# A change to a kernel

A Trainium2 kernel in raw Bass. Each change is traced through the code before it is run; then its result is given, and at the end why.

## The inputs

From the reference program:

~~~python
D_MODEL = 1024
BATCH = 1
SEQ = 1024
DEPTH = 2
DEC_BATCH = 8
DEC_SEQ = 8
PAST_LEN = 1024
PAGE_SIZE = 128
HEAD_DIM = 64
A_HEADS = 16
A_KV_HEADS = 4
A_GROUP = A_HEADS // A_KV_HEADS
A_WINDOW = 128
A_Q_W = A_HEADS * HEAD_DIM
A_KV_W = A_KV_HEADS * HEAD_DIM
A_QKV_WIDTH = A_Q_W + 2 * A_KV_W
B_SLOTS = 8
B_PATTERNS = ((128, 1), (512, 4), (2048, 16))
B_N_GROUPS = len(B_PATTERNS)
B_HEADS = B_N_GROUPS * B_SLOTS
B_MAX_WINDOW = max(w for w, _ in B_PATTERNS)
D_FF = -(-8 * D_MODEL // (3 * 256)) * 256
N_A_LAYERS = DEPTH // 2
N_B_LAYERS = DEPTH - N_A_LAYERS
BLOCK = 128
EPS = 1e-6
NEG = -1e30
kernel_name = 'yoco_swa_sink_dilated_decode_step'
_drawn_inputs = setup_inputs
def setup_inputs(seed: int = 0) -> dict:
    key = jax.random.key(seed)
    ks = jax.random.split(key, 18)
    wa = min(A_WINDOW, PAST_LEN)
    wb = min(B_MAX_WINDOW, PAST_LEN)
    def nrm(k, shape, scale=1.0):
        return scale * jax.random.normal(k, shape, jnp.float32)
    return {
        'x_prompt': nrm(ks[0], (BATCH, SEQ, D_MODEL)),
        'x_sample': nrm(ks[1], (DEC_BATCH, DEC_SEQ, D_MODEL)),
        'cache_a_k': nrm(ks[2], (N_A_LAYERS, DEC_BATCH, wa, A_KV_HEADS, HEAD_DIM)),
        'cache_a_v': nrm(ks[3], (N_A_LAYERS, DEC_BATCH, wa, A_KV_HEADS, HEAD_DIM)),
        'cache_b_k': nrm(ks[4], (DEC_BATCH, wb, B_SLOTS, HEAD_DIM)),
        'cache_b_v': nrm(ks[5], (DEC_BATCH, wb, B_SLOTS, HEAD_DIM)),
        'g_attn': 1.0 + nrm(ks[6], (DEPTH, D_MODEL), 0.05),
        'g_ffn': 1.0 + nrm(ks[7], (DEPTH, D_MODEL), 0.05),
        'w_qkv_a': nrm(ks[8], (N_A_LAYERS, D_MODEL, A_QKV_WIDTH), D_MODEL ** -0.5),
        'sinks_a': nrm(ks[9], (N_A_LAYERS, A_HEADS), 0.5),
        'w_o_a': nrm(ks[10], (N_A_LAYERS, A_Q_W, D_MODEL), A_Q_W ** -0.5),
        'g_kv': 1.0 + nrm(ks[11], (D_MODEL,), 0.05),
        'w_kv_s': nrm(ks[12], (D_MODEL, 2 * B_SLOTS * HEAD_DIM), D_MODEL ** -0.5),
        'w_q_b': nrm(ks[13], (N_B_LAYERS, D_MODEL, B_HEADS * HEAD_DIM), D_MODEL ** -0.5),
        'w_o_b': nrm(ks[14], (N_B_LAYERS, B_SLOTS * HEAD_DIM, D_MODEL), (B_SLOTS * HEAD_DIM) ** -0.5),
        'w_gate_up': nrm(ks[15], (DEPTH, D_MODEL, 2 * D_FF), D_MODEL ** -0.5),
        'w_down': nrm(ks[16], (DEPTH, D_FF, D_MODEL), D_FF ** -0.5),
        'g_final': 1.0 + nrm(ks[17], (D_MODEL,), 0.05),
    }
def setup_inputs(seed=0):
    import zlib
    import numpy as np
    out = dict(_drawn_inputs(seed))
    spreads = {}
    factors = {}
    for name, (base, spread) in spreads.items():
        noise = np.random.default_rng([zlib.crc32(name.encode()), seed]).standard_normal(out[name].shape)
        drawn = base * np.exp(spread * noise) if base else spread * noise
        out[name] = __import__('jax').numpy.asarray(drawn.astype(out[name].dtype))
    for name, factor in factors.items():
        out[name] = (out[name] * factor).astype(out[name].dtype)
    return out
~~~

## The kernel

This version passes the check below. Parts that the changes do not touch are left out, as marked.

~~~python
import numpy as np
import concourse.bass as bass
from concourse import mybir
from concourse.alu_op_type import AluOpType as ALU
F32 = mybir.dt.float32
F32R = mybir.dt.float32r
ACT = mybir.ActivationFunctionType
P = 128
DM = 1024
SEQ = 1024
NEWB, NEWT = 8, 8
NEW = NEWB * NEWT
# ... lines 13 to 18 left out
NG = len(PATTERNS)
DFF = -(-8 * DM // (3 * 256)) * 256
FT = DFF // P
# ... lines 22 to 29 left out
HALF = TOK // 2
CHK = HALF // 2
HP = KT // 2
PAIRS = FT // 2
CK = (3, 4, 4)
QP = KT // 2
NB = FT + QP * len(CK)
E7 = 7
# ... lines 38 to 46 left out
        self.first, self.groups, self.count, self.depth, self.order = {}, {}, {}, {}, []
# ... lines 48 to 59 left out
        at = self.order.index(name) + 1
# ... lines 61 to 63 left out
PLAN = Plan()
NI, NROWS = E7 * NB, 2 * NB
ORDER = ("B11", "B21", "T2", "T3", "T1", "B22", "T4")
def wide(n):
# ... lines 68 to 82 stand in the diff
OPERAND_AT = {(c, e, k): i for i, (c, e, k, h) in enumerate(OPERANDS)}
NOP = len(OPERANDS)
PIECE_HOME = {}
for _k in range(HP):
# ... lines 87 to 90 left out
def user_before(i):
    home = OPERANDS[i][3]
    for j in range(i - 1, -1, -1):
        if OPERANDS[j][3] == home:
            return last_of(OPERANDS[j][0]), OPERANDS[j][1]
    for (name, k), h in PIECE_HOME.items():
        if h == home:
            return FT - 1, ORDER.index(name)
    return None
# ... lines 100 to 110 stand in the diff
    ["B110", "B210", "T10", "T20", "T40", "B111", "B211", "T11", "T21", "T41", "B112", "B212", "T12", "T22", "T42",
      "B113", "B213", "T13", "T23", "T30", "T31", "T32", "T33", "B220", "B221", "B222", "B223", "T43"])
# ... lines 113 to 125 left out
def slot_of(y):
    return 2 + y % 2 if y >= NI - 2 else y % 4
# ... lines 128 to 133 left out
def program(nc, t):
    from contextlib import ExitStack
    ctx = ExitStack()
    with ctx:
        base = [16512]
        def at(name, shape, off, dt=F32):
            return nc.alloc_sbuf_tensor_at(name, shape, dt, offset=off)
# ... lines 141 to 163 left out
        R = base[0]
        assert R + 80640 <= 229344, R
        H4 = 4 * HALF
        o_slots = (o_wh, o_wl, o_wh + 4096, o_wl + 4096)
# ... lines 168 to 174 stand in the diff
        US = [at(f"US{q}", [P, TOK], o_hid[q] + W4) for q in range(5)]
        def home_parts(h):
# ... lines 177 to 193 left out
        UB = [at(f"UB{i}", [P, HALF], R + 56576 + H4 * i) for i in range(2)]
# ... lines 195 to 220 left out
        QB = at("QB", [P, 12 * TOK], R)
# ... lines 222 to 256 left out
        S = {n: ctx.enter_context(nc.semaphore("s_" + n)) for n in names}
        xin = [ctx.enter_context(nc.semaphore(f"s_xin{k}")) for k in range(KT)]
# ... lines 259 to 314 left out
        def store_q(n, j, r):
            at = q_at(n // 4, n % 4)
            q = QB[:, at * TOK:at * TOK + SEQ].rearrange("p (r i) -> p r i", r=r)
            for c, w in ((0, 384), (1, 384), (2, 256)):
                src = PS[:, 3 * j + c, 0:w].rearrange("p (i r) -> p r i", r=r)
# ... lines 320 to 347 left out
        def item_done(l, y):
            return S["part"], NI * l + y + 1
# ... lines 350 to 358 left out
        def side(row, e, w):
            return row[:, 0:2 * w * P].rearrange("p (k e n) -> p e k n", e=2, n=P)[:, e]
        def tiles_of(ap, w):
            return ap[:, 0:w * P].rearrange("p (k n) -> p k n", n=P)
        def half(ap, h):
            return ap[:, h * HALF:(h + 1) * HALF]
        def pieced(ap):
            return ap.rearrange("p (c n) -> p c n", c=2)
        ACC = (0, 6, 2, 4)
        ROW_BANKS = (6, 7, 0)
        def acc(a):
            return PS[:, ACC[a]:ACC[a] + 2, 0:CHK]
        def x_half(k, h):
            return XT[:, k * TOK + h * HALF:k * TOK + (h + 1) * HALF]
        def gain_of(l, k):
# ... lines 374 to 380 stand in the diff
        def raw_count(s, j):
# ... lines 382 to 385 left out
        def _(sp):
            def slab(s, j, nk, src):
# ... lines 388 to 390 left out
                sp.dma_start(RAW[:, j, 0:nk * P], src).then_inc(S[f"raw{j}"], 16)
            def slabs(name, w, skip=0, upto=None):
                s0, n, nk = PLAN.first[name], PLAN.count[name], PLAN.depth[name]
                def pair(i):
                    for j in range(2):
                        src = w[2 * i + j] if isinstance(i, int) else w[ds(2 * i + j, 1)].rearrange("a p n -> (a p) n")
# ... lines 397 to 402 left out
            for k in range(2):
                sp.dma_start(XT[:, k * TOK:(k + 1) * TOK], t["xT"][k]).then_inc(xin[k], 16)
            for j in range(2):
                sp.dma_start(RAW[:, j, part_k:], t["w_kA"][j][:, part_k:]).then_inc(S[f"raw{j}"], 16)
            for k in range(2, KT):
                sp.dma_start(XT[:, k * TOK:(k + 1) * TOK], t["xT"][k]).then_inc(xin[k], 16)
# ... lines 409 to 422 left out
            for k in range(KT):
                sp.wait_ge(S["ohi"], k + 1)
                sp.wait_ge(S["olo"], k + 1)
                sp.dma_start(XT[:, k * TOK:(k + 1) * TOK], t["xT"][k]).then_inc(xin[k], 16)
            slabs("oA", t["w_oA"], 1)
            def row_free(l, r):
                if r == 0:
                    sp.wait_ge(S["sa_outlo"] if l == 0 else S["sb_ol"], 4 if l == 0 else 16)
                    sp.wait_ge(S["slab"], PLAN.first[("oA", "oB")[l]] + 1)
                if r in (1, 2):
                    sp.wait_ge(S["wl"], PLAN.end(("oA", "oB")[l]) - (r == 1))
# ... lines 434 to 440 stand in the diff
                home = row_count(l, r)[0]
# ... lines 442 to 448 stand in the diff
                row(l, 2 * n)
                row(l, 2 * n + 1)
# ... lines 451 to 456 left out
            def back(l, mm, kp):
                sp.wait_ge(S["xsp"], 16 * KT * (l + 1))
                all_stored(l, kp)
                for m in (2 * mm, 2 * mm + 1):
                    sp.dma_start(XT[:, m * TOK:(m + 1) * TOK], xsp[l][m]).then_inc(xin[m], 16)
# ... lines 462 to 481 left out
            def load(l, lo, hi):
                for i in range(lo, hi):
# ... lines 484 to 490 stand in the diff
                    all_stored(l, kp)
                    if i >= 3:
                        sp.wait_ge(*operand_ready(l, i - 3))
                    sp.dma_start(BF[h][:], hid[l][kp, e]).then_inc(S[f"bl{i % 3}"], 16)
            def ffn_in(l):
                for r in range(3):
                    row(l, r)
# ... lines 498 to 511 left out
                row(l, 2 * FT + 2)
                load(l, 8, 12)
                row(l, 2 * FT + 3)
                load(l, 12, 28)
                store(l, FT - 1)
                rows(l, FT + 2)
                back(l, 3, PAIRS - 1)
# ... lines 519 to 538 stand in the diff
            slab(s0, 0, KT, t["w_kB"][0])
            sp.wait_ge(S["gwl"], E7 * (NB - 1) + 6)
# ... lines 541 to 608 left out
        def _(pool):
# ... lines 610 to 684 left out
            def sample(b):
                if b >= 2:
                    pool.wait_ge(S["sb_s"], b - 1)
                for kk in range(2):
                    src = QB[64 * kk:64 * kk + 64, :].rearrange("p (a g n) -> p g a n", a=4, g=NG)[:, :, :, SEQ + b * NEWT:SEQ + (b + 1) * NEWT]
                    dst = SQN[b % 2][64 * kk:64 * kk + 64, :, :, 8 * kk:8 * kk + 8]
                    nc.gpsimd.tensor_copy(dst, src).then_inc(S["sb_stage"], 1)
            def add(p, h):
# ... lines 693 to 734 left out
        def _(act):
# ... lines 736 to 815 left out
            def probs_a(p):
# ... lines 817 to 819 left out
                nc.scalar.copy(PA[set_a(p)][:, 1, :], PS[:, bank_a(2 * p + 1), :]).then_inc(S["a_pev1"], 1)
            def out_a(n):
                act.wait_ge(S["a_pv"], 2 * n + 2)
                at = (n // 2) * TOK + 512 * (n % 2)
                nc.scalar.copy(XT[:, at:at + 512], PS[:, 6 + n % 2, :]).then_inc(S["a_out"], 1)
            def out_hi(k):
# ... lines 826 to 830 left out
                nc.scalar.copy(XH[:, k * TOK:k * TOK + SEQ], XT[:, k * TOK:k * TOK + SEQ]).then_inc(S["ohi"], 1)
# ... lines 832 to 852 left out
            for q in range(2):
                act.wait_ge(S["sa_tr"], q + 1)
                nc.scalar.copy(PTA[:, 4 * q:4 * q + 4, :], PS[:, (2, 5)[q], :].rearrange("p (b n) -> p b n", b=4)).then_inc(S["sa_evA"], 1)
            for a in range(2):
                act.wait_ge(S["sa_pv"], a + 1)
                for kk in range(2):
                    src = PS[64 * kk:64 * kk + 64, (2, 5)[a], :].rearrange("p (b k g i) -> p k g b i", b=8, k=2, g=4)[:, kk]
                    dst = XH[64 * kk:64 * kk + 64, 0:KT * TOK].rearrange("p (k n) -> p k n", k=KT)[:, 4 * a:4 * a + 4, SEQ:TOK]
                    nc.scalar.copy(dst.rearrange("p g (b i) -> p g b i", b=8), src).then_inc(S["sa_out"], 1)
# ... lines 862 to 871 left out
            def sum_hi(l, name, kk):
                act.wait_ge(S["tf"], piece_count(PIECES_SUM, l, f"{name}{kk}"))
                if (l, name) == (0, "T4") and kk < HP - 1:
                    act.wait_ge(S["tl"], piece_count(PIECES_LO, l, f"T2{kk}"))
                nc.scalar.copy(TH[f"{name}{kk}"][:], PLAINS[l][f"{name}{kk}"][:]).then_inc(S["th"], 1)
# ... lines 877 to 883 stand in the diff
                if e == 0:
                    act.wait_ge(*row_ready(l, n, 0))
                    src = side(gate, 0, w)
                elif e == 1:
                    src = side(gate, 1, w)
                elif e == 2:
                    act.wait_ge(S["ws"], ws + 3)
                    src = side(gate, 0, w)
                elif e == 3:
                    act.wait_ge(S["ws"], ws + 2)
# ... lines 894 to 900 stand in the diff
                else:
                    act.wait_ge(*row_ready(l, n, 1))
                    src = side(up, 1, w)
                nc.scalar.copy(tiles_of(SLH[slot_of(y)], w), src).then_inc(S["gwh"], 1)
            def operand_hi(l, i):
                h = OPERANDS[i][3]
                act.wait_ge(*operand_ready(l, i))
                nc.scalar.copy(BH[h][:], BF[h][:]).then_inc(S["bh"], 1)
            def operands_at(l, n, place):
                for i in OPERANDS_IN.get((n, place), ()):
                    operand_hi(l, i)
# ... lines 912 to 1000 left out
            def factor_rows(l):
                for c, (a, w) in enumerate(CH):
                    act.wait_ge(S["trow"], 3 * l + c + 1)
                    nc.scalar.copy(RBF[:, a:a + w], PS[:, ROW_BANKS[c], 0:w]).then_inc(S["rb"], 1)
# ... lines 1005 to 1045 left out
            def tile_final(l, n, step):
                act.wait_ge(S["rev"], 10 * dense_block(l, n) + step)
            def high_when(l, m, e):
# ... lines 1049 to 1056 stand in the diff
                    squares(norm, 2 * mm, 0)
                operands_at(l, n, 0)
                act.wait_ge(*item_done(l, y))
                if q == 0:
                    act.wait_ge(S["gm"], 2 * FT * (l + 1))
                else:
                    act.wait_ge(S["rev"], 10 * dense_block(l, n - 1) + 5)
                nc.scalar.copy(pieced(UB[0][:]), acc(0)).then_inc(S["gu_u"], 1)
# ... lines 1065 to 1073 left out
                if tail and l == 1:
                    act.wait_ge(S["sq"], 4 * KT + 2 * mm + 2)
# ... lines 1076 to 1100 left out
                act.wait_ge(*item_done(0, NI - 1))
                split_hi("kB", 1, 1)
                squares(2, 7, 1)
# ... lines 1104 to 1110 stand in the diff
            roots(2, True)
            t_phase("kB", None)
# ... lines 1113 to 1115 left out
            v_phase(act, PLAN.first["vB"], 1, lambda m: VST[:, m, 0:256], True)
# ... lines 1117 to 1130 left out
            def probs_b(c):
# ... lines 1132 to 1134 left out
                nc.scalar.copy(PT[:, 1, :], PS[:, 3, :]).then_inc(S["pev1"], 1)
# ... lines 1136 to 1150 left out
            def sample_keys(b):
# ... lines 1152 to 1154 left out
                nc.scalar.copy(PTS[:, 0:4, :], PS[:, 5, :].rearrange("p (c n) -> p c n", c=4)).then_inc(S["sb_evA"], 1)
                act.wait_ge(S["sb_tr"], 2 * b + 2)
                nc.scalar.copy(PTS[:, 4:6, :], PS[:, 6, 0:256].rearrange("p (c n) -> p c n", c=2)).then_inc(S["sb_evA"], 1)
                nc.scalar.copy(PTS[0:64, 6, :], PS[0:64, 6, 256:384]).then_inc(S["sb_evA"], 1)
# ... lines 1159 to 1164 left out
            def sample_out(b):
                act.wait_ge(S["sb_otr"], b + 1)
                for kk in range(2):
                    src = PS[64 * kk:64 * kk + 64, 7, P:2 * P].rearrange("p (a n) -> p a n", a=4)[:, :, 8 * kk:8 * kk + 8]
# ... lines 1169 to 1233 left out
        def _(dve):
# ... lines 1235 to 1331 left out
                dve.sem_inc(S["turn"], 1)
# ... lines 1333 to 1396 left out
            nc.vector.tensor_tensor(SM[:, 40:48], SM[:, 16:24], SM[:, 32:40], ALU.add).then_inc(S["sa_p"], 1)
# ... lines 1398 to 1405 left out
            for a in range(2):
                for kk in range(2):
                    dve.wait_ge(S["sa_out"], 2 * a + kk + 1)
                    src = PS[64 * kk:64 * kk + 64, (2, 5)[a], :].rearrange("p (b k g i) -> p k g b i", b=8, k=2, g=4)[:, kk]
                    xh, xl = (X[64 * kk:64 * kk + 64, 0:KT * TOK].rearrange("p (k n) -> p k n", k=KT)[:, 4 * a:4 * a + 4, SEQ:TOK]
                              .rearrange("p g (b i) -> p g b i", b=8) for X in (XH, XL))
                    nc.vector.tensor_tensor(xl, src, xh.bitcast(F32), ALU.subtract).then_inc(S["sa_outlo"], 1)
# ... lines 1413 to 1417 left out
            def block_lo(l, name, kk):
                k, h = {"B11": (2 * kk, 0), "B21": (2 * kk + 1, 0), "B22": (2 * kk + 1, 1)}[name]
                dve.wait_ge(S["th"], piece_count(PIECES_HI, l, f"{name}{kk}"))
                nc.vector.scalar_tensor_tensor(TL[f"{name}{kk}"][:], x_half(k, h), gain_of(l, k), TH[f"{name}{kk}"][:].bitcast(F32),
                                               ALU.mult, ALU.subtract).then_inc(S["tl"], 1)
            def sum_of(l, name, kk):
# ... lines 1424 to 1428 left out
                nc.vector.scalar_tensor_tensor(PLAINS[l][f"{name}{kk}"][:], x_half(k, h), gain_of(l, k), PLAINS[l][f"{other}{kk}"][:],
                                               ALU.mult, ALU.subtract).then_inc(S["tf"], 1)
            def sum_lo(l, name, kk):
                dve.wait_ge(S["th"], piece_count(PIECES_HI, l, f"{name}{kk}"))
                nc.vector.tensor_tensor(TL[f"{name}{kk}"][:], PLAINS[l][f"{name}{kk}"][:], TH[f"{name}{kk}"][:].bitcast(F32),
                                        ALU.subtract).then_inc(S["tl"], 1)
# ... lines 1435 to 1455 stand in the diff
                    nc.vector.tensor_tensor(src, src, side(gate, 0, w), ALU.subtract).then_inc(S["ws"], 1)
            def operand_lo(l, i):
                h = OPERANDS[i][3]
                dve.wait_ge(S["bh"], NOP * l + i + 1)
                nc.vector.tensor_tensor(BL[h][:], BF[h][:], BH[h][:].bitcast(F32), ALU.subtract).then_inc(S["bq"], 1)
            def operands_at(l, n, place):
                for i in OPERANDS_IN.get((n, place), ()):
                    operand_lo(l, i)
# ... lines 1464 to 1518 left out
            def output_tiles(l, name, norm):
                s0, nk = PLAN.first[name], PLAN.depth[name]
                for m in range(KT):
# ... lines 1522 to 1525 left out
                    if l == 0:
                        dve.wait_ge(xin[m], 32)
# ... lines 1528 to 1532 left out
                    else:
# ... lines 1534 to 1540 stand in the diff
                F, g = FT * l + f, GS[hidden_slot(f)]
                dve.wait_ge(S["gev"], 7 * F + (1, 6)[h])
                nc.vector.tensor_tensor(half(g, h), half(g, h), half(RBF, h), ALU.mult).then_inc(S["gr"], 1)
            def with_p6(l, f):
                F, g, u = FT * l + f, GS[hidden_slot(f)], US[hidden_slot(f)]
                dve.wait_ge(*item_done(l, E7 * f + 2))
                nc.vector.tensor_tensor(pieced(half(g, 1)), pieced(half(u, 0)), acc(1), ALU.add).then_inc(S["gev"], 1)
            def with_p7(l, f):
                F, g, u = FT * l + f, GS[hidden_slot(f)], US[hidden_slot(f)]
                dve.wait_ge(S["gev"], 7 * F + 2)
                dve.wait_ge(*item_done(l, E7 * f + 3))
                nc.vector.tensor_tensor(pieced(half(u, 0)), pieced(half(g, 1)), acc(3), ALU.add).then_inc(S["gev"], 1)
            def with_p5(l, f):
                F, g, u = FT * l + f, GS[hidden_slot(f)], US[hidden_slot(f)]
                dve.wait_ge(S["gev"], 7 * F + 3)
                dve.wait_ge(*item_done(l, E7 * f + 4))
                nc.vector.tensor_tensor(pieced(half(g, 1)), pieced(half(g, 1)), acc(0), ALU.add).then_inc(S["gev"], 1)
                nc.vector.tensor_tensor(pieced(half(u, 1)), pieced(half(u, 0)), acc(0), ALU.add).then_inc(S["gev"], 1)
            def gate_late(l, f):
                F, g = FT * l + f, GS[hidden_slot(f)]
                dve.wait_ge(S["gev"], 7 * F + 4)
                dve.wait_ge(*item_done(l, E7 * f + 5))
                nc.vector.tensor_tensor(pieced(half(g, 1)), pieced(half(g, 1)), acc(2), ALU.add).then_inc(S["gev"], 1)
# ... lines 1564 to 1567 left out
            def up_late(l, f):
                F, u = FT * l + f, US[hidden_slot(f)]
                dve.wait_ge(S["gev"], 7 * F + 5)
                dve.wait_ge(*item_done(l, E7 * f + 6))
                nc.vector.tensor_tensor(pieced(half(u, 0)), pieced(half(u, 0)), acc(3), ALU.add).then_inc(S["gev"], 1)
# ... lines 1573 to 1580 left out
            def hidden_sums(l, f):
                K, g, u = 4 * (PAIRS * l + f // 2), GS[hidden_slot(f)], US[hidden_slot(f)]
                dve.wait_ge(S["ht"], 2 * (FT * l + f) + 2)
                if f % 2 == 0:
                    nc.vector.tensor_tensor(half(g, 0), half(u, 1), half(u, 0), ALU.subtract).then_inc(S["hs"], 1)
# ... lines 1586 to 1588 left out
                nc.vector.tensor_tensor(half(g, 0), half(u, 1), half(u0, 1), ALU.subtract).then_inc(S["hs"], 1)
                nc.vector.tensor_tensor(half(g, 1), half(u, 1), half(g0, 0), ALU.subtract).then_inc(S["hs"], 1)
                dve.wait_ge(S["hs"], K + 3)
                nc.vector.tensor_tensor(half(g0, 1), half(u, 0), half(g, 1), ALU.subtract).then_inc(S["hs"], 1)
# ... lines 1593 to 1596 left out
            def gate_up(l, f):
# ... lines 1598 to 1646 left out
                operands_at(l, f, 6)
# ... lines 1648 to 1650 left out
                    gate_scaled(l, f, 1)
                    by_rms(l, f, 0)
# ... lines 1653 to 1660 stand in the diff
                def step(k, out, a, b):
# ... lines 1662 to 1668 stand in the diff
                    last_part(l, n - 1)
                prepare(l, y + 3)
                if q == 0:
                    hidden_sums(l, FT - 1)
                operands_at(l, n, 0)
# ... lines 1674 to 1680 stand in the diff
                if tail:
                    add_squares(norm, t0 - 2, 0)
                after(1)
                step(2, pieced(x11), pieced(x11), acc(2))
                if last and l == 0:
                    low(2, 0)
                if not last:
# ... lines 1688 to 1722 left out
                else:
                    prepare(l, y + 8)
                    operands_at(l, n, 5)
                after(5)
                step(9, pieced(x12), pieced(x12), acc(2))
                if not last:
# ... lines 1729 to 1739 stand in the diff
                    dve.wait_ge(S["sqs"], 5 * KT - 2)
                dve.wait_ge(S["tadd"], n - 1)
                total = half(SQS, h)
                nc.vector.tensor_tensor(total, total, half(SQ[:, m % 2, :], h), ALU.add).then_inc(S["tadd"], 1)
# ... lines 1744 to 1750 stand in the diff
                last_part(l, NB - 1)
                if l == 0:
                    low(2, 6)
                    low(2, 7)
                    split_lo(PLAN.first["kB"] + 1, 1, KT)
# ... lines 1756 to 1777 left out
            def scores_b(c):
# ... lines 1779 to 1781 left out
                for e, (U, w) in enumerate(CALLS[c]):
# ... lines 1783 to 1786 left out
                    dve.sem_inc(S["turn"], 1)
# ... lines 1788 to 1861 left out
                dve.sem_inc(S["turn"], 1)
# ... lines 1863 to 1869 left out
                    dve.sem_inc(S["turn"], 1)
# ... lines 1871 to 1880 left out
            def sample_out(b):
                for kk in range(2):
                    dve.wait_ge(S["sb_oh"], 2 * b + kk + 1)
                    src = PS[64 * kk:64 * kk + 64, 7, P:2 * P].rearrange("p (a n) -> p a n", a=4)[:, :, 8 * kk:8 * kk + 8]
# ... lines 1885 to 1915 left out
            def last_product(h, k):
# ... lines 1917 to 1920 left out
                nc.vector.tensor_tensor(y, y, PS[:, b:b + 2, 0:CHK].unsqueeze(1).to_broadcast([P, 2, 2, CHK]), ALU.mult).then_inc(S["yt"], 1)
# ... lines 1922 to 1928 left out
        def _(pe):
            mm = nc.tensor.matmul
            def tiles(x, first=0):
                return lambda k, a, n: x[:, (k + first) * TOK + a:(k + first) * TOK + a + n]
            def slab(s, j, nk, hi, lo, fill, operand, release=False):
# ... lines 1934 to 1936 left out
                for k in range(nk):
                    if operand:
                        operand(k)
                    for n, (w, x) in enumerate(((WH, hi), (WH, lo), (WL, hi))):
                        for c, (a, width) in enumerate(CH):
                            ins = mm(PS[:, 3 * j + c, 0:width], w[:, j, k * P:(k + 1) * P], x(k, a, width),
# ... lines 1943 to 1946 left out
            def t_phase(name, hi, lo, operand, norm=None, columns=False, last=False, release=False):
                s0, n, nk, g0 = PLAN.first[name], PLAN.count[name], PLAN.depth[name], PLAN.groups[name]
# ... lines 1949 to 1955 stand in the diff
                if norm is not None:
                    pair(0)
                loop(pe, 0 if norm is None else 1, n // 2 - last - release, pair)
                if release:
                    pair(n // 2 - 1, True)
                if last:
                    slab(s0 + n - 2, 0, nk, hi, lo, g0 + n // 2 - 1, operand)
            def sums(norm, columns=False):
                pe.wait_ge(S["sqs"], KT * (norm + 1))
                for c, (a, w) in enumerate(CH):
                    if c == 2:
                        pe.wait_ge(S["std"], PLAN_S[norm] + 1)
                    mm(PS[:, 6 + c % 2, 0:w], ONES[:], SQS[:, a:a + w], start=True, stop=True).then_inc(S["sums"], 1)
# ... lines 1969 to 2005 left out
            def sum_chunk(c):
                a, w = CH[c]
                mm(PS[:, 6 + c % 2, 0:w], ONES[:], SQS[:, a:a + w], start=True, stop=True).then_inc(S["sums"], 1)
# ... lines 2009 to 2042 left out
            def dense_a(s, k):
                j, first = s % 2, PLAN.first["qA"]
# ... lines 2045 to 2170 left out
            for j in range(2):
                pe.wait_ge(S["wl"], PLAN.first["oA"] + j + 1)
# ... lines 2173 to 2194 left out
            def operand(l, n, e, k):
# ... lines 2196 to 2200 left out
                c = (n - FT) // QP
                i = OPERAND_AT[c, e, k]
                if (n - FT) % QP == 0:
# ... lines 2204 to 2217 stand in the diff
                pe.wait_ge(S["gev"], 7 * FT * l + 2)
                for m in range(MT):
                    n = min(P, TOK - m * P)
                    ins = mm(PS[0:n, 6, m:m + 1], SQS[:, m * P:m * P + n], ONES[:, 0:1], start=True, stop=True)
# ... lines 2222 to 2231 left out
            def bank_turn(l, n, a):
                if n == 0:
                    for j in ((0,), (), (0, 1), (1,))[a]:
                        pe.wait_ge(S[f"free{j}"], PLAN.groups[("oA", "oB")[l]] + KT // 2)
                elif n <= FT:
                    pe.wait_ge(S["gev"], 7 * (FT * l + n - 1) + (5, 2, 6, 7)[a])
# ... lines 2238 to 2244 stand in the diff
                product(l, n, 0, 0)
                bank_turn(l, n, 2)
                product(l, n, 1, 2)
                bank_turn(l, n, 1)
# ... lines 2249 to 2255 stand in the diff
                if gate:
                    pe.wait_ge(S["gev"], 7 * (FT * l + n) + 1)
                else:
                    pe.wait_ge(S["rev"], 10 * dense_block(l, n) + 2)
                product(l, n, 5, 2)
                if n == 0:
                    factor_rows(l)
                if gate:
                    pe.wait_ge(S["gev"], 7 * (FT * l + n) + 3)
# ... lines 2265 to 2273 stand in the diff
            v_phase(PLAN.first["vB"] + 2, 2, 2, WH2, WL2)
            v_read(3)
# ... lines 2276 to 2414 left out
            def last_rows(h):
                pe.wait_ge(S["trst"], 4 - h)
                for c in range(2):
                    for m in range(3):
                        n = min(P, CHK - m * P)
                        at = 6 * h + 3 * c + m
# ... lines 2421 to 2427 stand in the diff
            last_rows(0)
# ... lines 2429 to 2439 left out
def host_tables():
# ... lines 2441 to 2452 left out
    row = np.arange(P)
# ... lines 2454 to 2541 left out
~~~

## The check

Each version is built for the chip and then run in the instruction-level simulator with its race detector on. The run must end, and the outputs must be finite and agree with the reference within bounds. A version can fail by a data race, a semaphore race, a deadlock, NaN or inf, wrong values, a read of memory that it has not written, or a refusal by the build. The simulator fills memory that was never written with NaN and refuses most reads of bytes that still belong to an earlier tile.

## Change 1, to the kernel above

~~~diff
--- before.py
+++ after.py
@@ -68,15 +68,36 @@
     return HP if n < FT else CK[(n - FT) // QP]
 def last_of(c):
     return FT + QP * c + QP - 1
+DOUBLE = {last_of(c): last_of(c) + 1 for c in range(len(CK) - 1)}
+TOGETHER = ((0, 0), (0, 1), (0, 2), (1, 0), (0, 3), (1, 1), (0, 4), (1, 2), (0, 5), (1, 3), (0, 6), (1, 4), (1, 5), (1, 6))
+def item_order():
+    out = []
+    for n in range(NB):
+        if n in DOUBLE:
+            out += [(n + d, e) for d, e in TOGETHER]
+        elif n - 1 not in DOUBLE:
+            out += [(n, e) for e in range(E7)]
+    return out
+ITEMS = item_order()
+POS = {item: y for y, item in enumerate(ITEMS)}
+SETS = [n for n in range(FT, NB) if n - 1 not in DOUBLE]
+SET_OF = {n: i for i, n in enumerate(SETS)} | {n + 1: SETS.index(n) for n in DOUBLE}
+NSETS = len(SETS)
+def out_pair(n):
+    c, q = divmod(n - FT, QP)
+    return QP - 1 - q if c % 2 else q
+def copy_count(l, n):
+    return (FT + NSETS) * l + (n if n < FT else FT + SET_OF[n]) + 1
 def operand_blocks():
     x, r, s = (lambda *n: [("X", i) for i in n]), (lambda *n: [("R", i) for i in n]), (lambda *n: [("S", i) for i in n])
     first = [(e, k) for e in range(E7) for k in range(3)]
-    home0 = x(*range(12)) + r(1, 2, 4, 5) + x(12, 13, 14, 15) + r(7)
-    second = [(e, k) for e in range(E7) for k in range(4)]
-    home1 = r(8, 10, 11, 0, 3, 6, 9) + s(0, 1) + x(*range(12)) + r(1, 2, 4, 5) + x(12, 13, 14)
-    third = [(0, 0), (4, 0), (4, 1), (4, 2), (4, 3), (5, 0), (5, 1), (5, 2), (5, 3), (0, 1), (0, 2), (0, 3)]
-    third += [(1, k) for k in range(4)] + [(2, k) for k in range(4)] + [(3, k) for k in range(4)] + [(6, k) for k in range(4)]
-    home2 = x(15) + r(7, 8, 10, 11, 0, 3, 6, 9) + x(*range(15)) + r(1, 2, 4, 5)
+    home0 = x(*range(15)) + r(1, 2, 4, 5) + x(15) + r(7)
+    second = [(0, 0), (1, 0)] + [(4, k) for k in range(4)] + [(5, k) for k in range(3)] + [(0, k) for k in (1, 2, 3)]
+    second += [(1, k) for k in (1, 2, 3)] + [(2, k) for k in range(4)] + [(3, k) for k in range(4)] + [(5, 3)] + [(6, k) for k in range(4)]
+    home1 = s(0, 1) + r(8, 10, 11, 0, 3, 6, 9) + x(*range(15)) + r(1, 2, 4, 5)
+    third = [(0, 0), (3, 3)] + [(0, k) for k in (1, 2, 3)] + [(1, k) for k in range(4)] + [(2, k) for k in range(4)]
+    third += [(3, k) for k in range(3)] + [(e, k) for e in (4, 5, 6) for k in range(4)]
+    home2 = x(15) + r(7) + x(*range(14)) + r(8, 10, 11, 0, 3, 6, 9) + x(14) + r(1, 2, 4, 5)
     out = [(0, e, k, h) for (e, k), h in zip(first, home0)] + [(1, e, k, h) for (e, k), h in zip(second, home1)]
     return out + [(2, e, k, h) for (e, k), h in zip(third, home2)]
 OPERANDS = operand_blocks()
@@ -100,11 +121,12 @@
 OPERANDS_IN = {(21, 3): range(0, 3), (21, 4): range(3, 6), (21, 5): range(6, 9), (21, 6): range(9, 12),
                (22, 0): range(12, 14), (22, 1): range(14, 16), (22, 2): range(16, 18), (22, 3): range(18, 21),
                (23, 1): (21,), (23, 2): (22,), (23, 4): (23,), (23, 5): (24,), (24, 1): (25,), (24, 2): (26,), (24, 4): (27,),
-               (24, 5): (28,), (25, 0): (29,), (25, 3): range(30, 32), (25, 4): range(32, 34), (25, 5): range(34, 36),
-               (25, 6): range(36, 38), (26, 0): range(38, 40), (26, 1): range(40, 42), (26, 2): range(42, 44),
-               (26, 3): range(44, 46), (26, 4): range(46, 48), (26, 5): (48,), (27, 2): (49,), (28, 2): (50,),
-               (29, 2): range(51, 53), (29, 3): range(53, 55), (29, 4): range(55, 58), (29, 5): range(58, 61), (29, 6): range(61, 63),
-               (30, 0): range(63, 65), (30, 1): range(65, 67), (30, 2): range(67, 71), (30, 3): range(71, 75), (30, 4): range(75, 77)}
+               (24, 5): (28,), (25, 0): (29,), (25, 2): range(30, 33), (25, 4): range(33, 36), (25, 5): range(36, 39),
+               (25, 6): (39,), (25, 7): range(40, 42), (25, 8): range(42, 44), (25, 9): (44,), (25, 11): range(45, 48),
+               (25, 12): (48,), (27, 2): (49,), (28, 2): (50,), (29, 2): range(51, 54), (29, 3): range(54, 57),
+               (29, 4): range(57, 59), (29, 5): range(59, 61), (29, 6): range(61, 63), (29, 7): range(63, 65),
+               (29, 8): range(65, 67), (29, 9): range(67, 69), (29, 10): range(69, 71), (29, 11): range(71, 73),
+               (29, 12): range(73, 76), (29, 13): (76,)}
 PIECES_LO = (
     ["B220", "T30", "B221", "T31", "B222", "T32", "B110", "B111", "B112", "B113", "B210", "B211", "B212", "T20", "T21",
       "T22", "T10", "T11", "B213", "T23", "T33", "T12", "T13", "B223", "T40", "T41", "T42", "T43"],
@@ -168,7 +190,7 @@
         SLH = [at(f"SLH{q}", [P, HP * P], o_slots[q], F32R) for q in range(4)]
         SLL = [at(f"SLL{q}", [P, HP * P], o_slots[q] + 4 * HP * P, F32R) for q in range(4)]
         ROWS = [at(f"ROW{r}", [P, KT * P], o) for r, o in enumerate((o_raw, o_raw + 4096, R + 69632, R + 52224))]
-        XS = at("XS", [P, HP * P], R + 73728)
+        XS = [at(f"XS{i}", [P, HP * P], R + (73728, 76032)[i]) for i in range(2)]
         o_xt = 16512
         o_hid = [R + 60928] + [o_xt + 2 * W4 * s for s in (3, 0, 1, 2)]
         GS = [at(f"GS{q}", [P, TOK], o_hid[q]) for q in range(5)]
@@ -374,7 +396,7 @@
             n = (1, 4)[l] * KT + k
             return GAIN[:, n:n + 1]
         def dense_block(l, n):
-            return len(CK) * QP * l + n - FT
+            return NSETS * l + SET_OF[n]
         def operand_ready(l, i):
             return S[f"bl{i % 3}"], 16 * ((26 - (i % 3 == 2)) * l + i // 3 + 1)
         NORMED = {0: 0, 2: 1}
@@ -434,7 +456,7 @@
                 if r == 3:
                     sp.wait_ge(S["sqs"], KT * (2 + 2 * l))
                 if r >= 4:
-                    sp.wait_ge(S["gwl"], NI * l + E7 * (r // 2 - 2) + 6 + r % 2)
+                    sp.wait_ge(S["gwl"], NI * l + POS[r // 2 - 2, 5 + r % 2] + 1)
             def row(l, r):
                 row_free(l, r)
                 n, h = r // 2, r % 2
@@ -442,7 +464,7 @@
                 if n < FT:
                     sp.dma_start(ROWS[home][:], t[f"w_gu{l}0"][2 * n + h]).then_inc(S[f"row{home}"], 16)
                 else:
-                    c, mm = (n - FT) // QP, (n - FT) % QP
+                    c, mm = (n - FT) // QP, out_pair(n)
                     a, w = 2 * P * sum(CK[:c]), 2 * P * CK[c]
                     sp.dma_start(ROWS[home][:, 0:w], t[f"w_dn{l}0"][2 * mm + h][:, a:a + w]).then_inc(S[f"row{home}"], 16)
             def rows(l, n):
@@ -484,7 +506,7 @@
                     c, e, k, h = OPERANDS[i]
                     before = user_before(i)
                     if before:
-                        sp.wait_ge(*item_done(l, E7 * before[0] + before[1]))
+                        sp.wait_ge(*item_done(l, POS[before]))
                     else:
                         all_stored(l, PAIRS - 1)
                     kp = sum(CK[:c]) + k
@@ -519,20 +541,26 @@
                 load(l, 28, 30)
                 rows(l, FT + 3)
                 rows(l, FT + 4)
-                load(l, 30, 36)
+                load(l, 30, 42)
                 row(l, 2 * FT + 10)
-                load(l, 36, 39)
+                load(l, 42, 45)
                 row(l, 2 * FT + 11)
-                load(l, 39, 51)
-                for n in (6, 7, 8):
-                    rows(l, FT + n)
-                load(l, 51, 58)
+                load(l, 45, 48)
+                row(l, 2 * FT + 12)
+                load(l, 48, 49)
+                row(l, 2 * FT + 13)
+                load(l, 49, 51)
+                rows(l, FT + 7)
+                rows(l, FT + 8)
+                load(l, 51, 65)
                 row(l, 2 * FT + 18)
-                load(l, 58, 61)
+                load(l, 65, 69)
                 row(l, 2 * FT + 19)
-                load(l, 61, NOP)
-                for n in (10, 11):
-                    rows(l, FT + n)
+                load(l, 69, 73)
+                row(l, 2 * FT + 20)
+                load(l, 73, NOP)
+                row(l, 2 * FT + 21)
+                rows(l, FT + 11)
             ffn_in(0)
             s0 = PLAN.first["kB"]
             sp.wait_ge(S["gwl"], E7 * (NB - 1))
@@ -877,7 +905,7 @@
             def prepare(l, y):
                 if y >= NI:
                     return
-                n, e = divmod(y, E7)
+                n, e = ITEMS[y]
                 w, ws = wide(n), 4 * (NB * l + n)
                 act.wait_ge(*slot_free(l, y))
                 gate, up = row_of(l, n, 0), row_of(l, n, 1)
@@ -894,7 +922,7 @@
                     src = side(up, 0, w)
                 elif e == 4:
                     act.wait_ge(S["ws"], ws + 1)
-                    src = tiles_of(XS, w)
+                    src = tiles_of(XS[n - 1 in DOUBLE], w)
                 elif e == 5:
                     act.wait_ge(S["ws"], ws + 4)
                     src = side(gate, 1, w)
@@ -1049,8 +1077,19 @@
                 act.wait_ge(*item_done(l, E7 * (NB - 1) + e))
                 high(m)
             def down(l, n):
-                y, q = E7 * n, n - FT
+                y, q = POS[n, 0], n - FT
                 norm, mm, tail = 2 + 2 * l, q % QP - 1, n > NB - QP
+                if n in DOUBLE:
+                    for place in range(4):
+                        prepare(l, y + 3 + place)
+                        operands_at(l, n, place)
+                    act.wait_ge(*item_done(l, POS[n + 1, 0]))
+                    act.wait_ge(S["rev"], 10 * dense_block(l, n - 1) + 5)
+                    nc.scalar.copy(pieced(UB[0][:]), acc(0)).then_inc(S["gu_u"], 1)
+                    for place in range(4, 2 * E7):
+                        prepare(l, y + 3 + place)
+                        operands_at(l, n, place)
+                    return
                 prepare(l, y + 3)
                 if tail:
                     tile_final(l, n - 1, 9)
@@ -1104,7 +1143,7 @@
             def ffn(l):
                 for f in range(FT):
                     gate_up(l, f)
-                for n in range(FT, NB):
+                for n in SETS:
                     down(l, n)
             output_tiles(0, "oA", 1)
             ffn(0)
@@ -1435,21 +1474,21 @@
             def prepare(l, y):
                 if y >= NI:
                     return
-                n, e = divmod(y, E7)
+                n, e = ITEMS[y]
                 w, ws = wide(n), 4 * (NB * l + n)
                 dve.wait_ge(S["gwh"], NI * l + y + 1)
                 hi, lo = tiles_of(SLH[slot_of(y)], w).bitcast(F32), tiles_of(SLL[slot_of(y)], w)
                 gate, up = row_of(l, n, 0), row_of(l, n, 1)
-                src = (side(gate, 0, w), side(gate, 1, w), side(gate, 0, w), side(up, 0, w), tiles_of(XS, w), side(gate, 1, w),
+                src = (side(gate, 0, w), side(gate, 1, w), side(gate, 0, w), side(up, 0, w), tiles_of(XS[n - 1 in DOUBLE], w), side(gate, 1, w),
                        side(up, 1, w))[e]
                 nc.vector.tensor_tensor(lo, src, hi, ALU.subtract).then_inc(S["gwl"], 1)
                 if e == 0:
                     dve.wait_ge(*row_ready(l, n, 1))
-                    nc.vector.tensor_tensor(tiles_of(XS, w), side(up, 0, w), side(up, 1, w), ALU.add).then_inc(S["ws"], 1)
+                    nc.vector.tensor_tensor(tiles_of(XS[n - 1 in DOUBLE], w), side(up, 0, w), side(up, 1, w), ALU.add).then_inc(S["ws"], 1)
                     dve.wait_ge(S["ws"], ws + 1)
                     nc.vector.tensor_tensor(side(up, 0, w), side(gate, 0, w), side(up, 0, w), ALU.subtract).then_inc(S["ws"], 1)
                     dve.wait_ge(S["ws"], ws + 2)
-                    nc.vector.tensor_tensor(side(gate, 0, w), tiles_of(XS, w), side(gate, 0, w), ALU.subtract).then_inc(S["ws"], 1)
+                    nc.vector.tensor_tensor(side(gate, 0, w), tiles_of(XS[n - 1 in DOUBLE], w), side(gate, 0, w), ALU.subtract).then_inc(S["ws"], 1)
                 if e == 1:
                     dve.wait_ge(S["ws"], ws + 3)
                     dve.wait_ge(S["gwl"], NI * l + y + 1)
@@ -1534,7 +1573,7 @@
                         operands_second(m)
             def gate_early(l, f):
                 F, g, u = FT * l + f, GS[hidden_slot(f)], US[hidden_slot(f)]
-                dve.wait_ge(S["gu_u"], NB * l + f + 1)
+                dve.wait_ge(S["gu_u"], copy_count(l, f))
                 dve.wait_ge(*item_done(l, E7 * f + 1))
                 nc.vector.tensor_tensor(pieced(half(g, 0)), pieced(half(u, 0)), acc(2), ALU.add).then_inc(S["gev"], 1)
             def gate_scaled(l, f, h):
@@ -1653,8 +1692,8 @@
                 by_rms(l, f, 1)
                 hidden(l, f, 1)
             def down(l, n):
-                y, q, D, last = E7 * n, n - FT, 10 * dense_block(l, n), n == NB - 1
-                t0, t1 = 2 * (q % QP), 2 * (q % QP) + 1
+                y, q, D, last = POS[n, 0], n - FT, 10 * dense_block(l, n), n == NB - 1
+                t0, t1 = 2 * out_pair(n), 2 * out_pair(n) + 1
                 norm, tail = 2 + 2 * l, n > NB - QP
                 x11, x12, x21, x22 = x_half(t0, 0), x_half(t0, 1), x_half(t1, 0), x_half(t1, 1)
                 both = XT[:, t1 * TOK:(t1 + 1) * TOK].rearrange("p (h n) -> p h n", h=2)
@@ -1662,7 +1701,43 @@
                     dve.wait_ge(S["rev"], D + k - 1)
                     nc.vector.tensor_tensor(out, a, b, ALU.add).then_inc(S["rev"], 1)
                 def after(e):
-                    dve.wait_ge(*item_done(l, y + e))
+                    dve.wait_ge(*item_done(l, POS[n + (n in DOUBLE), e]))
+                def place(k):
+                    prepare(l, y + 3 + k)
+                    operands_at(l, n, k)
+                if n in DOUBLE:
+                    last_part(l, n - 1)
+                    for k in range(4):
+                        place(k)
+                    if q < QP:
+                        for m in (t0, t1):
+                            dve.wait_ge(xin[m], (48, 64)[l])
+                    dve.wait_ge(S["gu_u"], copy_count(l, n))
+                    step(1, x11, x11, UB[0][:])
+                    place(4)
+                    place(5)
+                    after(1)
+                    step(2, pieced(x11), pieced(x11), acc(2))
+                    place(6)
+                    place(7)
+                    after(2)
+                    step(3, pieced(UB[0][:]), pieced(UB[0][:]), acc(1))
+                    step(4, x12, x12, UB[0][:])
+                    place(8)
+                    place(9)
+                    after(3)
+                    step(5, pieced(UB[1][:]), pieced(UB[0][:]), acc(3))
+                    step(6, both, both, UB[1][:].unsqueeze(1).to_broadcast([P, 2, HALF]))
+                    place(10)
+                    place(11)
+                    after(4)
+                    step(7, pieced(x12), pieced(x12), acc(0))
+                    step(8, pieced(x22), pieced(x22), acc(0))
+                    place(12)
+                    after(5)
+                    step(9, pieced(x12), pieced(x12), acc(2))
+                    place(13)
+                    return
                 if q == 0:
                     finish(l, FT - 1)
                 else:
@@ -1674,7 +1749,7 @@
                 if q < QP:
                     for m in (t0, t1):
                         dve.wait_ge(xin[m], (48, 64)[l])
-                dve.wait_ge(S["gu_u"], NB * l + n + 1)
+                dve.wait_ge(S["gu_u"], copy_count(l, n))
                 step(1, x11, x11, UB[0][:])
                 prepare(l, y + 4)
                 operands_at(l, n, 1)
@@ -1729,11 +1804,12 @@
                     prepare(l, y + 9)
                     operands_at(l, n, 6)
             def last_part(l, n):
-                D, t1 = 10 * dense_block(l, n), 2 * ((n - FT) % QP) + 1
+                D, t1 = 10 * dense_block(l, n), 2 * out_pair(n) + 1
+                n += n in DOUBLE
                 dve.wait_ge(S["rev"], D + 9)
-                dve.wait_ge(*item_done(l, E7 * n + 6))
+                dve.wait_ge(*item_done(l, POS[n, 6]))
                 x21 = pieced(x_half(t1, 0))
-                nc.vector.tensor_tensor(x21, x21, acc(3), ALU.add).then_inc(S["rev"], 1)
+                nc.vector.tensor_tensor(x21, x21, acc(1 if n - 1 in DOUBLE else 3), ALU.add).then_inc(S["rev"], 1)
             def add_half(m, h, n):
                 dve.wait_ge(S["tsq"], n)
                 if m == 6 and h == 0:
@@ -1744,7 +1820,7 @@
             def ffn(l):
                 for f in range(FT):
                     gate_up(l, f)
-                for n in range(FT, NB):
+                for n in SETS:
                     down(l, n)
                 if l == 1:
                     add_half(6, 1, 3)
@@ -1949,7 +2025,7 @@
                 def pair(i, free=False):
                     for j in range(2):
                         if name == "kB" and isinstance(i, int) and i == 0:
-                            pe.wait_ge(S["rev"], 10 * len(CK) * QP - 1 + j)
+                            pe.wait_ge(S["rev"], 10 * NSETS - 1 + j)
                         slab(s0 + 2 * i + j, j, nk, hi, lo, g0 + i, operand, free and j == 1)
                         if norm is not None and isinstance(i, int) and i + j == 0:
                             sums(norm, columns)
@@ -2204,14 +2280,15 @@
                     pe.wait_ge(S["bq"], NOP * l + i + 1)
                 return BH[OPERANDS[i][3]], BL[OPERANDS[i][3]]
             def product(l, n, e, a):
-                q, w = slot_of(E7 * n + e), wide(n)
-                pe.wait_ge(S["gwl"], NI * l + E7 * n + e + 1)
+                q, w = slot_of(POS[n, e]), wide(n)
+                first, last = n - 1 not in DOUBLE, n not in DOUBLE
+                pe.wait_ge(S["gwl"], NI * l + POS[n, e] + 1)
                 for k in range(w):
                     hi, lo = operand(l, n, e, k)
                     for i, (s, x) in enumerate(((SLH[q], hi), (SLH[q], lo), (SLL[q], hi))):
                         for c in range(2):
                             ins = mm(PS[:, ACC[a] + c, 0:CHK], s[:, k * P:(k + 1) * P], x[:, c * CHK:(c + 1) * CHK],
-                                     start=(k == 0 and i == 0), stop=(k == w - 1 and i == 2))
+                                     start=(first and k == 0 and i == 0), stop=(last and k == w - 1 and i == 2))
                 ins.then_inc(S["part"], 1)
             def column_sums(l):
                 pe.wait_ge(S["sqs"], KT * (2 + 2 * l))
@@ -2238,7 +2315,8 @@
                     if n == 1 and a < 2:
                         pe.wait_ge(S["rb"], PLAN_R[1 + 2 * l] + 3)
                 else:
-                    pe.wait_ge(S["rev"], 10 * dense_block(l, n - 1) + (8, 3, 9, 10)[a])
+                    turn = (8, 10, 9, 5) if n - 2 in DOUBLE else (8, 3, 9, 10)
+                    pe.wait_ge(S["rev"], 10 * dense_block(l, n - 1) + turn[a])
             def seven(l, n):
                 gate = n < FT
                 bank_turn(l, n, 0)
@@ -2249,7 +2327,7 @@
                 product(l, n, 2, 1)
                 bank_turn(l, n, 3)
                 product(l, n, 3, 3)
-                pe.wait_ge(S["gu_u"], NB * l + n + 1)
+                pe.wait_ge(S["gu_u"], copy_count(l, n))
                 product(l, n, 4, 0)
                 if n == 0:
                     column_sums(l)
@@ -2265,9 +2343,37 @@
                 else:
                     pe.wait_ge(S["rev"], 10 * dense_block(l, n) + 5)
                 product(l, n, 6, 3)
+            def both_chunks(l, n):
+                D = 10 * dense_block(l, n)
+                bank_turn(l, n, 0)
+                product(l, n, 0, 0)
+                bank_turn(l, n, 2)
+                product(l, n, 1, 2)
+                bank_turn(l, n, 1)
+                product(l, n, 2, 1)
+                product(l, n + 1, 0, 0)
+                bank_turn(l, n, 3)
+                product(l, n, 3, 3)
+                product(l, n + 1, 1, 2)
+                pe.wait_ge(S["gu_u"], copy_count(l, n))
+                product(l, n, 4, 0)
+                product(l, n + 1, 2, 1)
+                pe.wait_ge(S["rev"], D + 2)
+                product(l, n, 5, 2)
+                product(l, n + 1, 3, 3)
+                pe.wait_ge(S["rev"], D + 3)
+                product(l, n, 6, 1)
+                product(l, n + 1, 4, 0)
+                product(l, n + 1, 5, 2)
+                product(l, n + 1, 6, 1)
             def ffn(l):
-                for n in range(NB):
+                for n in range(FT):
                     seven(l, n)
+                for n in SETS:
+                    if n in DOUBLE:
+                        both_chunks(l, n)
+                    else:
+                        seven(l, n)
             ffn(0)
             t_phase("kB", XHT, XLT, xn_ready(2), 2, True)
             v_phase(PLAN.first["vB"], 1, 2, after="kB")
@@ -2421,7 +2527,7 @@
                         ins = nc.tensor.transpose(PS[:, 2 * (1 - h) + c, m * P:m * P + n], RST[0:n, at:at + 1].to_broadcast([n, P]),
                                                   IDN[0:n, 0:n])
                 ins.then_inc(S["trow"], 1)
-            pe.wait_ge(S["rev"], 10 * 2 * len(CK) * QP - 1)
+            pe.wait_ge(S["rev"], 10 * 2 * NSETS - 1)
             last_columns(1)
             last_rows(1)
             last_columns(0)
~~~

### Trace

1. Hunks in order.
   - Tables: DOUBLE, TOGETHER, ITEMS, POS, SETS, out_pair, copy_count; new homes for operands of all three chunks.
   - OPERANDS_IN: places up to 13.
   - XS becomes two 2048-byte tiles, at R+73728 and R+76032.
   - dense_block and row_free use SET_OF and POS. The row DMA uses out_pair. The operand load waits on POS.
   - ffn_in: load/row interleaving changed from `load(l, 30, ...)` on.
   - ScalarE prepare/down; VectorE prepare/gate_early/down/last_part; kB entry wait; product start/stop; bank_turn; both_chunks; final rev wait.

2. Numbers. DFF=2816, FT=22, QP=4, NB=34, NI=238, PAIRS=11. DOUBLE={25:26, 29:30}. SETS is 22,23,24,25,27,28,29,31,32,33, so NSETS=10. out_pair gives 0,1,2,3 / 3,2,1,0 / 0,1,2,3: blocks 25 and 26 both own pair 3, and 29 and 30 both own pair 0. Sharing the accumulators is therefore algebraically right.

3. Do both_chunks and TOGETHER agree? With y=POS[25,0], the list gives (25,0) y, (25,1) y+1, (25,2) y+2, (26,0) y+3, (25,3) y+4, (26,1) y+5, (25,4) y+6, (26,2) y+7, (25,5) y+8, (26,3) y+9, (25,6) y+10, (26,4) y+11, (26,5) y+12, (26,6) y+13. The PE calls follow that order, so the `part` count matches POS.

4. PSUM groups. Acc 0 holds P0 at y and y+3; the copy waits for item y+3, and (25,4) waits for `gu_u`. Acc 2 is read by step 2 after y+5, and (25,5) waits for D+2. Acc 1 is read by step 3 after y+7, and (25,6) waits for D+3. Acc 3 is read by step 5 after y+9 and reused only in the next set. start is set only in the first block and stop only in the second. Each accumulator has its own two banks, so no other group's `first_mm` clears its bits.

5. Next set's banks: for n=27, `turn = (8, 10, 9, 5)`. Acc 1 now waits for step 10, because last_part reads `acc(1 if n - 1 in DOUBLE else 3)` after `n += n in DOUBLE`. Acc 3 waits for step 5, its last reader. These agree.

6. Slot lookahead. place(k) prepares y+3+k, whose slot frees at item y+k-1. place(5) needs y+4, place(7) needs y+6 (after gu_u), place(9) needs y+8 (after D+2), place(11) needs y+10 (after D+3), place(13) needs y+12. Each producer precedes its place on VectorE, and the following set starts at y+17, the next item. No cycle here.

7. `ws` counts. Block 25 makes its four increments at items y and y+1, and block 26 at y+3 and y+5, still in block order. `ws = 4 * (NB * l + n)` stays right. Rows of 25 and 26 are consecutive. Row 54 waits for the gwl of (25,5), its last gate read, and row 55 for (25,6). Closed.

8. XS[1] covers R+76032 to R+78080, inside `R + 80640`. Which tile sat there is in left-out lines, so overlap cannot be settled from print; no finding rests on it.

9. Chunk 1 reuse inside the double set. i=30..32 (x0..x2) wait for (25,0) and are taken at place 2, needed by y+3. i=33..35 wait for (25,1), place 4, needed by y+5. i=39 (x9) waits for (25,3), place 6, needed by y+7. i=42,43 wait for (25,4), place 8, needed by y+9. i=48 (r5) waits for (25,6)=y+10, place 12, needed by y+13. On SP, row 54 (gwl of y+8, made at place 5) stands before load(42,45), and row 57 (gwl of y+13, place 10) before load(49,51). These are in a feasible order.

10. The early part of the operand list has also moved. home0 has 15+4+1+1=21 entries, so i=21 is the first entry of home1. The old home1 began r(8,10,11,0,3,6,9), giving i=21..27, and `s(0, 1)` stood at i=28, 29. The new home1 is `s(0, 1) + r(8, ...)`, so S0 and S1 are now i=21 and 22. What does their load wait for?

11. user_before(21) finds no earlier operand in S0, then searches PIECE_HOME. The lines filling it are left out, but its key is a (name, k) pair. ORDER has 7 names and k runs over HP=4, so there are 28 pieces. The first 28 old operands used X0..X15 and R0..R11, 28 distinct homes. That leaves no piece for S0 or S1, so the result is `return None`.

12. With None, SP executes `all_stored(l, PAIRS - 1)`. Its body is left out, but its use in `back(l, 3, PAIRS - 1)`, right before hidden slots in XT are overwritten, makes it the wait for the stores through pair 10, that is hidden tiles 20 and 21. Who issues the last of these?

13. The printed SP order, unchanged by the diff, is: `row(l, 2 * FT + 3)`, `load(l, 12, 28)`, `store(l, FT - 1)`, `rows(l, FT + 2)`, `back(l, 3, PAIRS - 1)`, then `load(l, 28, 30)`. In the old version i=28, 29, the S homes, came after `store(l, FT - 1)`, and the boundary at 28 fitted exactly. Now i=21 is inside `load(l, 12, 28)`. SP stops there for a completion count whose last increments come from DMAs that SP itself issues one statement later.

14. Could another home assignment have needed the same wait early? If any X or R home lacked a piece, its old load with i<28 would have made the same wait before the store, and the earlier version could not have ended. This supports step 11. Could another queue issue tile 21's store? `store(l, FT - 1)` is printed in the SP program, so no.

15. Spread of the stall. SP never loads i=21 nor rows 48 and 49 (`rows(l, FT + 2)`). ScalarE's prepare of (24,0) waits on row_ready for a row that never arrives. VectorE then waits on gwh and PE on gwl and part. Nothing raises the store count except SP. This happens in layer 0, on every schedule.

16. Remaining places. Tail squares for n=31 wait for `tile_final(l, n - 1, 9)`, which maps to the set of 29 and 30, whose pair 0 is final. The kB wait `10 * NSETS - 1` and the final `10 * 2 * NSETS - 1` match ten rev steps per set. gate_early's copy_count is 32l+f+1, and each layer makes 22+10 copies. No fault.

17. Weighing. The arithmetic, banks and slots of the double sets hold. The S homes moved ahead of the last hidden store, whose completion their load awaits, form a certain self-wait on the SP queue in layer 0, before the new double-set code runs at all. The residual doubt lies in the left-out bodies of all_stored and PIECE_HOME. The forecast is a deadlock.

Verdict before the run: it deadlocks (chance of passing: 7 in 100).

### Result

The version deadlocked.

~~~text
DeadlockException: Deadlock detected!
simulate(): machine quiescent with 11 timeline(s) still parked — deadlock:
  Core 0: SP waits for an instruction of its own.
  The program has branches, so an instruction said to be still to come may never run.
  Core 0: SP is stuck at I-728 (EventSemaphore, just before kernel.py:516): s_hst0 (Sem141) is 592 and must be >= 672. SP I-755 (DMACopy, kernel.py:498) would add 16, but comes 14 instructions after this wait, on the same engine; 46 more instructions would add to it.
  Core 0: PE is stuck at I-18619 (EventSemaphore, just before kernel.py:2290): s_rev (Sem139) is 11 and must be >= 12. DVE I-8087 (TensorTensor, kernel.py:1702) would add 1, but comes 2 instructions after I-8084, where DVE is stuck; 188 more instructions would add to it.
  Core 0: DVE is stuck at I-8084 (TensorTensor, kernel.py:1499): s_bh (Sem146) is 21 and must be >= 22. ACT I-3464 (TensorCopy, kernel.py:936) would add 1, but ACT is stuck at it; 132 more instructions would add to it.
  Core 0: PL is stuck at I-1979 (TensorTens
~~~

## Trying a fix

Steps 10 to 13 hold. SP's I-728 wants `s_hst0` at 672 with 592 reached; I-755 follows it. DVE wants `s_bh` 22, operand 21. A repair must put S0 and S1 back at 28 and 29, behind `store(l, FT - 1)`; swapping two groups of `home1` leaves every `load` boundary alone.

~~~diff
--- before.py
+++ after.py
@@ -95,5 +95,5 @@
     second = [(0, 0), (1, 0)] + [(4, k) for k in range(4)] + [(5, k) for k in range(3)] + [(0, k) for k in (1, 2, 3)]
     second += [(1, k) for k in (1, 2, 3)] + [(2, k) for k in range(4)] + [(3, k) for k in range(4)] + [(5, 3)] + [(6, k) for k in range(4)]
-    home1 = s(0, 1) + r(8, 10, 11, 0, 3, 6, 9) + x(*range(15)) + r(1, 2, 4, 5)
+    home1 = r(8, 10, 11, 0, 3, 6, 9) + s(0, 1) + x(*range(15)) + r(1, 2, 4, 5)
     third = [(0, 0), (3, 3)] + [(0, k) for k in (1, 2, 3)] + [(1, k) for k in range(4)] + [(2, k) for k in range(4)]
     third += [(3, k) for k in range(3)] + [(e, k) for e in (4, 5, 6) for k in range(4)]
~~~

Operands 21 to 27 take the R homes they had before the change, and 28 and 29 take S0 and S1 after the last hidden store. The X homes stay put, and the third chunk's R homes come free no later than before. Recounting loads, rows and places through both double sets shows no cycle. The main risk is what the first fault hid: the placement of the second `XS` tile, whose neighbours are not printed, and the double-set code, not yet run. Chance of passing: 77 in 100.

The patched version passed the check.

The run confirms the order: no self-wait on SP is left, and both double sets ran to correct outputs, though not on a chip. The patch cures the fault and adds no wait. It keeps the double sets and every `load` boundary; only the homes of operands 21 to 29 move. That a repair "must" put S0 and S1 back at 28 and 29 was too strict: their loads only have to stand behind the last hidden store. Loading from operand 21 on behind `store(l, FT - 1)` is another possible place, untested, and would hold back the loads of seven R homes that need no such wait.

## Why change 1 failed

The rule comes from the code and the message: a queue cannot pass a wait that only its own later instructions satisfy. Before the change the list positions protected these lines: the loads of the two S homes needed all hidden stores, and they stood exactly at the `load` boundary behind the last of them. Nothing else in the printed code ties the order of `home1` to that boundary. A chip's SP queue would hang too (not run).

The trace in hindsight. The forecast was right, by the right cause. Steps 10 to 13 decided it.

Step 15 is false in its chain. "ScalarE's prepare of (24,0) waits on row_ready" is not where ACT stops: `OPERANDS_IN` has `(23, 1): (21,)`, and ACT is stuck at operand 21's copy. "VectorE then waits on gwh and PE on gwl and part" is false as well: DVE waits for `s_bh` >= 22, and PE for `s_rev` >= 12.

Steps 11 and 12 rested on the left-out `PIECE_HOME` and `all_stored` bodies; the result confirms the wait. The patched version settles step 8's doubt about XS[1] for the simulator.

To carry over. When a change reorders operands or their homes in a load list, recompute for each moved index which wait its load takes, and check that the increments it needs are issued earlier on that queue, or on another one that can reach them without waiting for this load.
